# A change to a kernel

A Trainium2 kernel in Tile for eight cores. Each change is traced through the code before it is run; then its result is given, and at the end why.

## The inputs

From the reference program:

~~~python
D_MODEL = 1024
BATCH = 1
SEQ = 2048
DEPTH = 1
HEAD_DIM = 64
CONV_HEADS = 6
CONV_DIM = CONV_HEADS * HEAD_DIM
FOURIER_HEADS = 4
FOURIER_DIM = FOURIER_HEADS * HEAD_DIM
POOL_WINDOWS = (2, 4, 8, 16)
POOL_GROUPS = len(POOL_WINDOWS)
POOL_GROUP_DIM = 96
POOL_DIM = POOL_GROUPS * POOL_GROUP_DIM
MIX_DIM = CONV_DIM + FOURIER_DIM + POOL_DIM
IN_PROJ_DIM = 3 * CONV_DIM + FOURIER_DIM + POOL_DIM
CONV_WIDTH = 3
D_FF = ((8 * D_MODEL // 3 + 255) // 256) * 256
EPS = 1e-6
kernel_name = "hybrid_conv_fourier_pool_encoder"
_drawn_inputs = setup_float32
def setup_float32(seed: int = 0) -> dict:
    key = jax.random.key(0)
    ks = jax.random.split(key, 16)
    f32 = jnp.float32
    nrm = lambda k, shape, fan: jax.random.normal(k, shape, f32) * (fan ** -0.5)
    return {
        "x": jax.random.normal(ks[0], (BATCH, SEQ, D_MODEL), f32),
        "g_mix": 1.0 + 0.02 * jax.random.normal(ks[1], (DEPTH, D_MODEL), f32),
        "w_in": nrm(ks[2], (DEPTH, D_MODEL, IN_PROJ_DIM), D_MODEL),
        "w_conv": nrm(ks[3], (DEPTH, CONV_WIDTH, CONV_DIM), CONV_WIDTH),
        "w_fourier": nrm(ks[4], (DEPTH, FOURIER_HEADS, HEAD_DIM, HEAD_DIM), HEAD_DIM),
        "w_pool": nrm(ks[5], (DEPTH, POOL_GROUPS, POOL_GROUP_DIM, POOL_GROUP_DIM), POOL_GROUP_DIM),
        "pool_scale": 1.0 + 0.02 * jax.random.normal(ks[6], (DEPTH, POOL_DIM), f32),
        "w_out": nrm(ks[7], (DEPTH, MIX_DIM, D_MODEL), MIX_DIM),
        "g_ffn": 1.0 + 0.02 * jax.random.normal(ks[8], (DEPTH, D_MODEL), f32),
        "w1": nrm(ks[9], (DEPTH, D_MODEL, D_FF), D_MODEL),
        "w3": nrm(ks[10], (DEPTH, D_MODEL, D_FF), D_MODEL),
        "w2": nrm(ks[11], (DEPTH, D_FF, D_MODEL), D_FF),
        "g_final": 1.0 + 0.02 * jax.random.normal(ks[12], (D_MODEL,), f32),
    }
def setup_float32(seed=0):
    import zlib
    import numpy as np
    out = dict(_drawn_inputs(seed))
    spreads = {}
    factors = {'g_mix': 2.682, 'pool_scale': 19.852, 'g_ffn': 20.891, 'g_final': 24.031}
    for name, (base, spread) in spreads.items():
        noise = np.random.default_rng([zlib.crc32(name.encode()), seed]).standard_normal(out[name].shape)
        drawn = base * np.exp(spread * noise) if base else spread * noise
        out[name] = __import__('jax').numpy.asarray(drawn.astype(out[name].dtype))
    for name, factor in factors.items():
        out[name] = (out[name] * factor).astype(out[name].dtype)
    return out
def setup_inputs():
    return {k: jnp.asarray(v).astype(jnp.bfloat16) for k, v in setup_float32(0).items()}
~~~

## The kernel

This version passes the check below. Lines that stand in the diff are not repeated here, as marked.

~~~python
import numpy as np
import ml_dtypes
# ... lines 3 to 8 stand in the diff
ALU = mybir.AluOpType
S, D, FF = 2048, 1024, 2816
NCORE = 8
ROWS = S // NCORE
EPS = 1e-6
WINS = (2, 4, 8, 16)
HALO = 8
BAND = 136
def input_shard_spec():
    return {}
def _tables():
    bf = ml_dtypes.bfloat16
    s = np.arange(1024)
    dft = np.zeros((NCORE, 128, 8, 512), np.float32)
    for r in range(NCORE):
        for par in range(2):
            k = 256 * r + 2 * np.arange(128) + par
            ph = 2 * np.pi * ((s[:, None] * k[None, :]) % S) / S
            m = np.concatenate([np.cos(ph), np.sin(ph)], 1)
            dft[r, :, :, 256 * par : 256 * par + 256] = m.reshape(8, 128, 256).transpose(1, 0, 2)
    c = np.arange(64)
    th = 2 * np.pi * ((c[:, None] * c[None, :]) % 64) / 64
    nrm = 1.0 / np.sqrt(S * 64.0)
    cs = np.zeros((128, 256), np.float32)
    for h in range(2):
        cs[64 * h : 64 * h + 64, 64 * h : 64 * h + 64] = np.cos(th) * nrm
# ... lines 35 to 44 stand in the diff
            for t in range(256):
                T = 256 * r + t
                lo, hi = max(T - w // 2, 0), min(T + w // 2, S)
                for q in range(lo, hi):
                    full[q - 256 * r + 8, t] = 1.0 / (hi - lo)
# ... lines 50 to 72 stand in the diff
    out = outs[0][0]
# ... lines 74 to 307 stand in the diff
        hT = s2.tile([128, 22, ROWS], BF, name="hT")
        w2t = []
        for j in range(11):
# ... lines 311 to 347 stand in the diff
~~~

## The check

Each version is built for the chip and then run in the instruction-level simulator with its race detector on. The run must end, and the outputs must be finite and agree with the reference within bounds. A version can fail by a data race, a semaphore race, a deadlock, NaN or inf, wrong values, a read of memory that it has not written, or a refusal by the build. The simulator fills memory that was never written with NaN and refuses most reads of bytes that still belong to an earlier tile. Tile gives a tile its slot at its first write; tiles of one tag take their slots in the order in which the code first writes them, while other ready work may be reordered; a deadlock over slots is found when the kernel is built. The race detector takes semaphore waits and drains, with what follows from them, as order. Queue order serves between TensorE's matmuls and transposes, except in the row-tile case below; on another engine it does not order a compute instruction's write after an earlier compute instruction's read, whatever the distance. It also counts as data races, when nothing orders them, two engines on one PSUM bank and 32-partition quadrant, reads included; two matmuls from different row tiles of one tiling mode into one bank and quadrant; and two Pool instructions in which different Q7 cores both read or both write the same 16 partitions, the cores being counted from each operand's start partition. A wait on an engine's compute instruction covers its earlier compute instructions. Most reads of SBUF or PSUM bytes last written under another tensor's name are refused, padding included.

## Change 1, to the kernel above

~~~diff
--- before.py
+++ after.py
@@ -3,6 +3,7 @@
 import concourse.bass as bass
 import concourse.tile as tile
 from concourse import mybir
+from concourse.replica_groups import get_cc_xor_peer_info
 BF = mybir.dt.bfloat16
 F32 = mybir.dt.float32
 AF = mybir.ActivationFunctionType
@@ -35,10 +36,10 @@
         cs[64 * h : 64 * h + 64, 128 + 64 * h : 128 + 64 * h + 64] = -np.sin(th) * nrm
     small = np.concatenate([np.eye(128, dtype=np.float32), cs], 1)
     band = np.zeros((NCORE, 128, 4, 2, BAND), np.float32)
-    bandh = np.zeros((NCORE, 16, 4, 256), np.float32)
-    mask = np.ones((NCORE, 16, 1), np.float32)
-    mask[0, :8] = 0
-    mask[7, 8:] = 0
+    bandh = np.zeros((NCORE, 16, 1032), np.float32)
+    bandh[:, :, 1024] = 1.0
+    bandh[0, :8, 1024] = 0.0
+    bandh[7, 8:, 1024] = 0.0
     for r in range(NCORE):
         for g, w in enumerate(WINS):
             full = np.zeros((272, 256), np.float32)
@@ -50,23 +51,23 @@
                 full[t + 8, t] -= 1.0
             band[r, :, g, 0] = full[8:136, 0:BAND]
             band[r, :, g, 1] = full[136:264, 256 - BAND :]
-            bandh[r, 0:8, g] = full[0:8]
-            bandh[r, 8:16, g] = full[264:272]
+            bandh[r, 0:8, 256 * g : 256 * g + 256] = full[0:8]
+            bandh[r, 8:16, 256 * g : 256 * g + 256] = full[264:272]
     return (
         dft.reshape(NCORE * 128, 4096).astype(bf),
         small.astype(bf),
+        np.tile(np.eye(64, dtype=np.float32), (2, 2)),
         band.reshape(NCORE * 128, 8 * BAND).astype(bf),
-        bandh.reshape(NCORE * 16, 1024).astype(bf),
-        mask.reshape(NCORE * 16, 1),
+        bandh.reshape(NCORE * 16, 1032).astype(bf),
     )
 def kernel(tc: tile.TileContext, ins: dict, outs: list) -> None:
     nc = tc.nc
-    dft_np, small_np, band_np, bandh_np, mask_np = _tables()
+    dft_np, small_np, comb_np, band_np, bandh_np = _tables()
     dft_d = nc.inline_tensor(dft_np, name="dft_tab")
     small_d = nc.inline_tensor(small_np, name="small_tab")
+    comb_d = nc.inline_tensor(comb_np, name="comb_tab")
     band_d = nc.inline_tensor(band_np, name="band_tab")
     bandh_d = nc.inline_tensor(bandh_np, name="bandh_tab")
-    mask_d = nc.inline_tensor(mask_np, name="mask_tab")
     x = ins["x"][0]
     w_in, w_out = ins["w_in"][0], ins["w_out"][0]
     w1, w3, w2 = ins["w1"][0], ins["w3"][0], ins["w2"][0]
@@ -74,234 +75,299 @@
     pid = nc.partition_id()
     groups = [list(range(NCORE))]
     mm = nc.tensor.matmul
+    V, A, G = nc.vector, nc.scalar, nc.gpsimd
+    def after(inst, dep, sync=True):
+        cls = mybir.DependencyClass.Sync if sync else mybir.DependencyClass.NoSync
+        tc.add_manual_dep(
+            inst.ins, dep.ins.name, mybir.DependencyInfo(cls, mybir.DependencyReason.DATA), reason="order"
+        )
     with (
         tc.sbuf_pool(name="keep", bufs=1) as keep,
         tc.sbuf_pool(name="wff", bufs=1) as wff,
         tc.psum_pool(name="ps", bufs=8) as pp,
+        tc.manual_schedule(engines={mybir.EngineType.PE, mybir.EngineType.SP}),
     ):
         def bank(name="bank"):
             return pp.tile([128, 512], F32, name=name, tag="bank")
-        xs = keep.tile([128, 2, D], BF, name="xs")
-        x1 = keep.tile([128, 2, D], F32, name="x1")
+        x1b = keep.tile([128, 2, D], BF, name="x1b")
         xnT2 = keep.tile([128, 8, ROWS], BF, name="xnT2")
-        small = keep.tile([128, 384], BF, name="small")
-        ident = small[:, 0:128]
+        ident = keep.tile([128, 128], BF, name="ident")
+        comb = keep.tile([128, 128], F32, name="comb")
         prm = keep.tile([128, 32], F32, name="prm")
         gfin = keep.tile([128, D], BF, name="gfin")
-        st = keep.tile([128, 32], F32, name="st")
+        gfin2 = keep.tile([128, 512], BF, name="gfin2")
+        st = keep.tile([128, 40], F32, name="st")
         neghalf = keep.tile([128, 1], F32, name="neghalf")
-        diag = keep.tile([128, 6, 128], BF, name="diag")
+        diag = keep.tile([128, 2, 128], BF, name="diag")
         def rstd(dst, ss, n=128):
-            nc.gpsimd.tensor_scalar(dst, ss, EPS, None, ALU.add)
-            nc.gpsimd.tensor_tensor(dst, dst, neghalf[:n, :], ALU.pow)
+            V.tensor_scalar(ss, ss, EPS, None, ALU.add)
+            G.tensor_tensor(dst, ss, neghalf[:n, :], ALU.pow)
         s1cm = tc.sbuf_pool(name="stage1", bufs=1)
         s1 = s1cm.__enter__()
+        warm = s1.tile([128, 512], BF, name="warm", tag="wb1")
+        V.memset(warm[:], 0.0)
+        V.memset(neghalf[:], -0.5)
+        ones = s1.tile([128, 128], F32, name="ones")
+        V.memset(ones[:], 1.0)
+        xs = s1.tile([128, 2, D], BF, name="xs")
+        xh = s1.tile([16, D], BF, name="xh")
+        prow = s1.tile([8, 128], BF, name="prow")
+        prow2 = s1.tile([17, 128], BF, name="prow2")
+        pscr = s1.tile([4, 96], BF, name="pscr")
+        bandh = s1.tile([16, 1032], BF, name="bandh")
+        A.dma_start(ident[:], small_d[:, 0:128])
+        A.dma_start(prow[:], ins["g_mix"].rearrange("o (k p) -> (o k) p", p=128))
         for t in range(2):
             nc.sync.dma_start(xs[:, t, :], x[bass.ds(pid * ROWS + 128 * t, 128), :])
-        xh = s1.tile([16, D], BF, name="xh")
-        maskt = s1.tile([16, 1], F32, name="maskt")
-        prow = s1.tile([25, 128], BF, name="prow")
-        pscr = s1.tile([4, 96], BF, name="pscr")
-        nc.scalar.dma_start(small[:], small_d[:, :])
-        nc.scalar.dma_start(prow[0:8, :], ins["g_mix"].rearrange("o (k p) -> (o k) p", p=128))
-        nc.scalar.dma_start(prow[8:16, :], ins["g_ffn"].rearrange("o (k p) -> (o k) p", p=128))
-        nc.scalar.dma_start(prow[16:25, :], ins["w_conv"][0].rearrange("w (k p) -> (w k) p", p=128))
-        nc.scalar.dma_start(pscr[:], ins["pool_scale"].rearrange("o (k p) -> (o k) p", p=96))
+        A.dma_start(xh[0:8, :], x[bass.ds(((pid + 7) % 8) * ROWS + 248, 8), :])
+        A.dma_start(xh[8:16, :], x[bass.ds(((pid + 1) % 8) * ROWS, 8), :])
+        A.dma_start(bandh[:], bandh_d[bass.ds(pid * 16, 16), :])
         wf = s1.tile([128, 8, 256], BF, name="wf", tag="wf")
         wp = s1.tile([128, 8, 384], BF, name="wp")
-        wb = s1.tile([128, 8, 1152], BF, name="wb")
+        wbt = [s1.tile([128, 8, 384], BF, name=f"wb{i}", tag=f"wb{i}") for i in range(3)]
         w_in_v = w_in.rearrange("(k p) n -> p k n", p=128)
         nc.sync.dma_start(wf[:], w_in_v[:, :, 1152:1408])
-        nc.scalar.dma_start(xh[0:8, :], x[bass.ds(((pid + 7) % 8) * ROWS + 248, 8), :])
-        nc.scalar.dma_start(xh[8:16, :], x[bass.ds(((pid + 1) % 8) * ROWS, 8), :])
-        nc.scalar.dma_start(maskt[:], mask_d[bass.ds(pid * 16, 16), :])
-        nc.sync.dma_start(wb[:, :, 384:1152], w_in_v[:, :, 384:1152])
-        nc.sync.dma_start(wb[:, :, 0:384], w_in_v[:, :, 0:384])
         nc.sync.dma_start(wp[:], w_in_v[:, :, 1408:1792])
-        dft = s1.tile([128, 8, 512], BF, name="dft")
-        nc.sync.dma_start(dft[:], dft_d[bass.ds(pid * 128, 128), :].rearrange("p (k n) -> p k n", n=512))
         band = s1.tile([128, 4, 2, BAND], BF, name="band")
-        bandh = s1.tile([16, 4, 256], BF, name="bandh")
-        nc.scalar.dma_start(
+        nc.sync.dma_start(
             band[:], band_d[bass.ds(pid * 128, 128), :].rearrange("p (g a b) -> p g a b", g=4, a=2)
         )
-        nc.scalar.dma_start(bandh[:], bandh_d[bass.ds(pid * 16, 16), :].rearrange("p (g b) -> p g b", g=4))
+        nc.sync.dma_start(wbt[1][:], w_in_v[:, :, 384:768])
         wpl = s1.tile([96, 4, 96], BF, name="wpl")
-        nc.scalar.dma_start(wpl[:], ins["w_pool"][0].rearrange("g d e -> d g e"))
+        nc.sync.dma_start(wpl[:], ins["w_pool"][0].rearrange("g d e -> d g e"))
+        nc.sync.dma_start(prow2[0:8, :], ins["g_ffn"].rearrange("o (k p) -> (o k) p", p=128))
+        nc.sync.dma_start(prow2[8:17, :], ins["w_conv"][0].rearrange("w (k p) -> (w k) p", p=128))
+        nc.sync.dma_start(pscr[:], ins["pool_scale"].rearrange("o (k p) -> (o k) p", p=96))
+        nc.sync.dma_start(wbt[2][:], w_in_v[:, :, 768:1152])
         wfb = s1.tile([128, 2, 128], BF, name="wfb")
-        nc.vector.memset(wfb[:], 0.0)
-        for c in range(2):
-            for h in range(2):
-                nc.scalar.dma_start(
-                    wfb[64 * h : 64 * h + 64, c, 64 * h : 64 * h + 64], ins["w_fourier"][0, 2 * c + h]
+        G.memset(wfb[:], 0.0)
+        wfv = ins["w_fourier"][0].rearrange("(c h) d e -> h d c e", h=2)
+        for h in range(2):
+            nc.sync.dma_start(wfb[64 * h : 64 * h + 64, :, 64 * h : 64 * h + 64], wfv[h])
+        nc.sync.dma_start(wbt[0][:], w_in_v[:, :, 0:384])
+        cs = s1.tile([128, 256], BF, name="cs")
+        nc.sync.dma_start(cs[:], small_d[:, 128:384])
+        nc.sync.dma_start(comb[:], comb_d[:, :])
+        wb_ = bank()
+        for i in range(8):
+            mm(wb_[:], warm[:, 0:128], warm[:], start=True, stop=True)
+        pt = bank()
+        mm(pt[:, 0:8], prow[:], ident[0:8, 0:8], start=True, stop=True)
+        V.tensor_copy(prm[:, 0:8], pt[:, 0:8])
+        xnT = s1.tile([128, 8, 272], BF, name="xnT")
+        xhT = s1.tile([128, 8, 16], BF, name="xhT")
+        junk = s1.tile([128, D], BF, name="junk")
+        dg = s1.tile([128, 2, 128], F32, name="dg")
+        dgh = s1.tile([16, 16], F32, name="dgh")
+        for t in range(2):
+            A.activation(junk[:], xs[:, t, :], AF.Square, scale=1.0 / 32, accum_out=st[:, t : t + 1])
+            rstd(st[:, 4 + t : 5 + t], st[:, t : t + 1])
+            V.tensor_scalar(dg[:, t, :], ident[:], st[:, 4 + t : 5 + t], None, ALU.mult)
+            for q in range(2):
+                b = bank()
+                for i in range(4):
+                    k = 4 * q + i
+                    mm(b[:, 128 * i : 128 * i + 128], xs[:, t, 128 * k : 128 * k + 128], ident[:], start=True, stop=True)
+                V.tensor_tensor(
+                    xnT[:, 4 * q : 4 * q + 4, 8 + 128 * t : 136 + 128 * t],
+                    b[:].rearrange("p (k n) -> p k n", n=128),
+                    prm[:, 4 * q : 4 * q + 4].unsqueeze(2).to_broadcast([128, 4, 128]),
+                    ALU.mult,
                 )
+        A.activation(junk[0:16, :], xh[:], AF.Square, scale=1.0 / 32, accum_out=st[0:16, 2:3])
+        rstd(st[0:16, 6:7], st[0:16, 2:3], 16)
+        V.tensor_scalar(st[0:16, 7:8], st[0:16, 6:7], bandh[:, 1024:1025], None, ALU.mult)
+        V.tensor_scalar(dgh[:], ident[0:16, 0:16], st[0:16, 7:8], None, ALU.mult)
+        b = bank()
+        for k in range(8):
+            mm(b[:, 16 * k : 16 * k + 16], xh[:, 128 * k : 128 * k + 128], ident[0:16, 0:16], start=True, stop=True)
+        V.tensor_tensor(
+            xhT[:],
+            b[:, 0:128].rearrange("p (k n) -> p k n", n=16),
+            prm[:, 0:8].unsqueeze(2).to_broadcast([128, 8, 16]),
+            ALU.mult,
+        )
+        G.tensor_copy(xnT[:, :, 0:8], xhT[:, :, 0:8])
+        G.tensor_copy(xnT[:, :, 264:272], xhT[:, :, 8:16])
+        U = s1.tile([128, 2, 256], BF, name="U")
+        every = s1.tile([128, 8, 512], BF, name="every")
+        for t in range(2):
+            b = bank()
+            for k in range(8):
+                mm(b[:, 0:256], xnT[:, k, 8 + 128 * t : 136 + 128 * t], wf[:, k, :], start=k == 0, stop=k == 7)
+            V.tensor_scalar(U[:, t, :], b[:, 0:256], st[:, 4 + t : 5 + t], None, ALU.mult)
+        with tc.collective(replica_groups=groups, shared_outs=[every[:]], sems=1) as cc:
+            cc.remote_dma_broadcast_einops(
+                every[:], U[:].rearrange("p a b -> p (a b)"), remote_sem=cc.sems[0], repeat="R p f -> S p R f"
+            )
+            cc.wait_inc(cc.sems[0], 16, acquire=[every[:]])
+        rb = s1.tile([128, 2, 272], F32, name="rb")
+        b = bank()
+        mm(b[:, 256:272], ones[0:16, :], dgh[:], start=True, stop=True)
+        for t in range(2):
+            mm(b[:, 128 * t : 128 * t + 128], ones[:], dg[:, t, :], start=True, stop=True)
+        A.copy(rb[:, 0, 8:264], b[:, 0:256])
+        A.copy(rb[:, 0, 0:8], b[:, 256:264])
+        A.copy(rb[:, 0, 264:272], b[:, 264:272])
+        A.activation(rb[:, 1, :], rb[:, 0, :], AF.Square)
+        upr = s1.tile([128, 2, 384], BF, name="upr")
+        uph = s1.tile([16, 384], BF, name="uph")
+        for t in range(2):
+            b = bank()
+            for k in range(8):
+                mm(b[:, 0:384], xnT[:, k, 8 + 128 * t : 136 + 128 * t], wp[:, k, :], start=k == 0, stop=k == 7)
+            hold = A.activation(upr[:, t, :], b[:, 0:384], AF.Copy, scale=st[:, 4 + t : 5 + t])
+        b = bank()
+        for k in range(8):
+            mm(b[0:16, 0:384], xhT[:, k, :], wp[:, k, :], start=k == 0, stop=k == 7)
+        A.activation(uph[:], b[0:16, 0:384], AF.Copy, scale=st[0:16, 7:8])
+        dft = s1.tile([128, 8, 512], BF, name="dft")
+        d = nc.sync.dma_start(dft[:], dft_d[bass.ds(pid * 128, 128), :].rearrange("p (k n) -> p k n", n=512))
+        after(d, hold)
         wo = s1.tile([128, 5, D], BF, name="wo")
         wop = s1.tile([96, 4, D], BF, name="wop")
         nc.sync.dma_start(wo[:], w_out[0:640, :].rearrange("(k p) n -> p k n", p=128))
         nc.sync.dma_start(wop[:], w_out[640:1024, :].rearrange("(k p) n -> p k n", p=96))
-        nc.scalar.dma_start(gfin[:], ins["g_final"][:].partition_broadcast(128))
         w1t, w3t = [], []
         w1v = w1.rearrange("(k p) n -> p k n", p=128)
         w3v = w3.rearrange("(k p) n -> p k n", p=128)
         for j in range(11):
             a = wff.tile([128, 8, 256], BF, name=f"w1_{j}", offset=8192 * j)
-            b = wff.tile([128, 8, 256], BF, name=f"w3_{j}", offset=8192 * j + 4096)
+            c = wff.tile([128, 8, 256], BF, name=f"w3_{j}", offset=8192 * j + 4096)
             nc.sync.dma_start(a[:], w1v[:, :, 256 * j : 256 * j + 256])
-            nc.sync.dma_start(b[:], w3v[:, :, 256 * j : 256 * j + 256])
+            nc.sync.dma_start(c[:], w3v[:, :, 256 * j : 256 * j + 256])
             w1t.append(a)
-            w3t.append(b)
-        nc.vector.memset(neghalf[:], -0.5)
-        junk = s1.tile([128, D], BF, name="junk")
+            w3t.append(c)
+        nc.sync.dma_start(gfin[:], ins["g_final"][:].partition_broadcast(128))
+        for h in range(2):
+            nc.sync.dma_start(gfin2[64 * h : 64 * h + 64, :], ins["g_final"][512 * h : 512 * h + 512].partition_broadcast(64))
+        poolT = s1.tile([96, 4, ROWS], BF, name="poolT")
+        yc = s1.tile([96, 4, ROWS], BF, name="yc")
+        for g in range(4):
+            b = bank()
+            sl = slice(96 * g, 96 * g + 96)
+            mm(b[0:96, 0:BAND], upr[:, 0, sl], band[:, g, 0, :], start=True, stop=False, skip_group_check=True)
+            mm(b[0:96, 256 - BAND : 256], upr[:, 1, sl], band[:, g, 1, :], start=False, stop=False, skip_group_check=True)
+            mm(b[0:96, 0:256], uph[:, sl], bandh[:, 256 * g : 256 * g + 256], start=False, stop=True, skip_group_check=True)
+            A.copy(poolT[:, g, :], b[0:96, 0:256])
+        ya = s1.tile([128, 3, ROWS], BF, name="ya")
+        def proj(w, c, lo, n):
+            b = bank()
+            for k in range(8):
+                mm(b[:, 0:n], w[:, k, 128 * c : 128 * c + 128], xnT[:, k, lo : lo + n], start=k == 0, stop=k == 7)
+            return b
+        csbs, t0s = [], []
+        for c in range(3):
+            b = proj(wbt[1], c, 7, 258)
+            csb = s1.tile([128, 258], F32, name="csb", bufs=3)
+            V.tensor_tensor(csb[:], b[:, 0:258], rb[:, 1, 7:265], ALU.mult)
+            csbs.append(csb)
         pt = bank()
-        mm(pt[:, 0:25], prow[:], ident[0:25, 0:25], start=True, stop=True)
+        mm(pt[:, 0:17], prow2[:], ident[0:17, 0:17], start=True, stop=True)
         mm(pt[0:96, 32:36], pscr[:], ident[0:4, 0:4], start=True, stop=True)
-        nc.vector.tensor_copy(prm[:, 0:25], pt[:, 0:25])
-        nc.vector.tensor_copy(prm[0:96, 25:29], pt[0:96, 32:36])
-        xnT = s1.tile([128, 8, 272], BF, name="xnT")
-        xhT = s1.tile([128, 8, 16], BF, name="xhT")
-        for t in range(2):
-            nc.scalar.activation(junk[:], xs[:, t, :], AF.Square, scale=1.0 / 32, accum_out=st[:, t : t + 1])
-            rstd(st[:, 4 + t : 5 + t], st[:, t : t + 1])
-            nc.vector.tensor_scalar(diag[:, t, :], ident, st[:, 4 + t : 5 + t], None, ALU.mult)
+        V.tensor_copy(prm[:, 8:25], pt[:, 0:17])
+        V.tensor_copy(prm[0:96, 25:29], pt[0:96, 32:36])
+        for g in range(4):
+            b = bank()
+            mm(b[0:96, 0:256], wpl[:, g, :], poolT[:, g, :], start=True, stop=True)
+            A.activation(yc[:, g, :], b[0:96, 0:256], AF.Copy, scale=prm[0:96, 25 + g : 26 + g])
+        for c in range(3):
+            b = proj(wbt[2], c, 7, 258)
+            u = s1.tile([128, 258], F32, name="u", bufs=2)
+            t0 = s1.tile([128, 256], F32, name="t0", bufs=3)
+            V.tensor_tensor(u[:], csbs[c][:], b[:, 0:258], ALU.mult)
+            A.activation(t0[:], u[:, 0:256], AF.Copy, scale=prm[:, 16 + c : 17 + c])
+            V.scalar_tensor_tensor(t0[:], u[:, 1:257], prm[:, 19 + c : 20 + c], t0[:], ALU.mult, ALU.add)
+            V.scalar_tensor_tensor(t0[:], u[:, 2:258], prm[:, 22 + c : 23 + c], t0[:], ALU.mult, ALU.add)
+            t0s.append(t0)
+        Mcs = s1.tile([128, 2, 2, 128], BF, name="Mcs")
+        for c in range(2):
+            b = bank()
+            for i in range(2):
+                mm(b[:, 128 * i : 128 * i + 128], cs[:, 128 * i : 128 * i + 128], wfb[:, c, :], start=True, stop=True)
+            A.copy(Mcs[:, c, :, :], b[:, 0:256].rearrange("p (i n) -> p i n", n=128))
+        for c in range(3):
+            b = proj(wbt[0], c, 8, 256)
+            V.tensor_tensor(t0s[c][:], t0s[c][:], rb[:, 0, 8:264], ALU.mult)
+            V.tensor_tensor(ya[:, c, :], t0s[c][:], b[:, 0:256], ALU.mult)
+        Up = s1.tile([128, 4, 512], BF, name="Up", tag="wf")
+        Um = s1.tile([128, 4, 512], BF, name="Um", tag="wb1")
+        for i in range(2):
+            sl = slice(2 * i, 2 * i + 2)
+            V.tensor_tensor(Up[:, sl], every[:, 2 * i : 2 * i + 2, :], every[:, 4 + 2 * i : 6 + 2 * i, :], ALU.add)
+        for i in range(2):
+            sl = slice(2 * i, 2 * i + 2)
+            V.tensor_tensor(Um[:, sl], every[:, 2 * i : 2 * i + 2, :], every[:, 4 + 2 * i : 6 + 2 * i, :], ALU.subtract)
+        yb = s1.tile([128, 2, ROWS], BF, name="yb")
+        PQ = [s1.tile([128, 2, 128, 2], BF, name=f"PQ{c}") for c in range(2)]
+        for par, src in enumerate((Up, Um)):
+            for c in range(2):
+                b = bank()
+                for kt in range(8):
+                    o = (kt % 2) * 256 + 128 * c
+                    mm(
+                        b[:, 0:256],
+                        src[:, kt // 2, o : o + 128],
+                        dft[:, kt, 256 * par : 256 * par + 256],
+                        start=kt == 0,
+                        stop=kt == 7,
+                    )
+                A.copy(PQ[c][:, :, :, par], b[:, 0:256].rearrange("p (i n) -> p i n", n=128))
+        def terms(t, n):
+            rs, ns = slice(128 * t, 128 * t + 128), slice(512 * n, 512 * n + 512)
+            r = [(ya[:, c, rs], wo[:, c, ns]) for c in range(3)]
+            r += [(yc[:, g, rs], wop[:, g, ns]) for g in range(4)]
+            return r + [(yb[:, c, rs], wo[:, 3 + c, ns]) for c in range(2)]
+        def run(b, tm, i0, i1):
+            for i in range(i0, i1):
+                mm(b[:], tm[i][0], tm[i][1], start=i == 0, stop=i == len(tm) - 1)
+        def fourier_out():
+            for c in range(2):
+                b = bank()
+                for i in range(2):
+                    mm(b[:, 0:256], Mcs[:, c, i, :], PQ[c][:, i].rearrange("p a b -> p (a b)"), start=i == 0, stop=i == 1)
+                A.copy(yb[:, c, :], b[:, 0:256])
+        def resid(b, t, n):
+            ns = slice(512 * n, 512 * n + 512)
+            V.tensor_tensor(x1b[:, t, ns], b[:], xs[:, t, ns], ALU.add)
+            A.activation(
+                junk[:, 0:512], x1b[:, t, ns], AF.Square, scale=1.0 / 32, accum_out=st[:, 8 + 2 * t + n : 9 + 2 * t + n]
+            )
+        def norm2(t):
+            V.tensor_scalar(st[:, 12 + t : 13 + t], st[:, 8 + 2 * t : 9 + 2 * t], st[:, 9 + 2 * t : 10 + 2 * t], EPS, ALU.add, ALU.add)
+            G.tensor_tensor(st[:, 14 + t : 15 + t], st[:, 12 + t : 13 + t], neghalf[:], ALU.pow)
+            V.tensor_scalar(diag[:, t, :], ident[:], st[:, 14 + t : 15 + t], None, ALU.mult)
+        def trans2(t):
             for q in range(2):
                 b = bank()
                 for i in range(4):
                     k = 4 * q + i
-                    mm(b[:, 128 * i : 128 * i + 128], xs[:, t, 128 * k : 128 * k + 128], diag[:, t, :], start=True, stop=True)
-                nc.vector.tensor_tensor(
-                    xnT[:, 4 * q : 4 * q + 4, 8 + 128 * t : 136 + 128 * t],
-                    b[:].rearrange("p (k n) -> p k n", n=128),
-                    prm[:, 4 * q : 4 * q + 4].unsqueeze(2).to_broadcast([128, 4, 128]),
-                    ALU.mult,
-                )
-        U = s1.tile([128, 2, 256], BF, name="U")
-        every = s1.tile([128, 8, 512], BF, name="every")
-        for t in range(2):
-            b = bank()
-            for k in range(8):
-                mm(b[:, 0:256], xnT[:, k, 8 + 128 * t : 136 + 128 * t], wf[:, k, :], start=k == 0, stop=k == 7)
-            nc.vector.tensor_copy(U[:, t, :], b[:, 0:256])
-        with tc.collective(replica_groups=groups, shared_outs=[every[:]], sems=1) as cc:
-            inc = cc.remote_dma_broadcast_einops(
-                every[:], U[:].rearrange("p a b -> p (a b)"), remote_sem=cc.sems[0], repeat="R p f -> S p R f"
-            )
-            cc.wait_inc(cc.sems[0], 16, acquire=[every[:]])
-        nc.scalar.activation(junk[0:16, :], xh[:], AF.Square, scale=1.0 / 32, accum_out=st[0:16, 2:3])
-        rstd(st[0:16, 6:7], st[0:16, 2:3], 16)
-        nc.vector.tensor_scalar(diag[0:16, 2, 0:16], ident[0:16, 0:16], st[0:16, 6:7], maskt[:], ALU.mult, ALU.mult)
-        b = bank()
-        for k in range(8):
-            mm(b[:, 16 * k : 16 * k + 16], xh[:, 128 * k : 128 * k + 128], diag[0:16, 2, 0:16], start=True, stop=True)
-        nc.vector.tensor_tensor(
-            xhT[:],
-            b[:, 0:128].rearrange("p (k n) -> p k n", n=16),
-            prm[:, 0:8].unsqueeze(2).to_broadcast([128, 8, 16]),
-            ALU.mult,
-        )
-        nc.gpsimd.tensor_copy(xnT[:, :, 0:8], xhT[:, :, 0:8])
-        nc.gpsimd.tensor_copy(xnT[:, :, 264:272], xhT[:, :, 8:16])
-        ya = s1.tile([128, 3, ROWS], BF, name="ya")
-        for c in range(3):
-            pc, ph, pb = bank(), bank(), bank()
-            for p_, off, lo, n in ((pc, 384, 7, 258), (ph, 768, 7, 258), (pb, 0, 8, 256)):
-                for k in range(8):
-                    mm(
-                        p_[:, 0:n],
-                        wb[:, k, off + 128 * c : off + 128 * c + 128],
-                        xnT[:, k, lo : lo + n],
-                        start=k == 0,
-                        stop=k == 7,
-                    )
-            csb = s1.tile([128, 258], F32, name="csb", bufs=2)
-            u = s1.tile([128, 258], F32, name="u", bufs=2)
-            t0 = s1.tile([128, 256], F32, name="t0", bufs=2)
-            nc.scalar.copy(csb[:], pc[:, 0:258])
-            nc.vector.tensor_tensor(u[:], csb[:], ph[:, 0:258], ALU.mult)
-            nc.vector.tensor_scalar(t0[:], u[:, 0:256], prm[:, 16 + c : 17 + c], None, ALU.mult)
-            nc.vector.scalar_tensor_tensor(t0[:], u[:, 1:257], prm[:, 19 + c : 20 + c], t0[:], ALU.mult, ALU.add)
-            nc.vector.scalar_tensor_tensor(t0[:], u[:, 2:258], prm[:, 22 + c : 23 + c], t0[:], ALU.mult, ALU.add)
-            nc.vector.tensor_tensor(ya[:, c, :], t0[:], pb[:, 0:256], ALU.mult)
-        upr = s1.tile([128, 2, 384], BF, name="upr")
-        uph = s1.tile([16, 384], BF, name="uph")
-        for t in range(2):
-            b = bank()
-            for k in range(8):
-                mm(b[:, 0:384], xnT[:, k, 8 + 128 * t : 136 + 128 * t], wp[:, k, :], start=k == 0, stop=k == 7)
-            nc.scalar.copy(upr[:, t, :], b[:, 0:384])
-        b = bank()
-        for k in range(8):
-            mm(b[0:16, 0:384], xhT[:, k, :], wp[:, k, :], start=k == 0, stop=k == 7)
-        nc.scalar.copy(uph[:], b[0:16, 0:384])
-        poolT = s1.tile([96, 4, ROWS], BF, name="poolT")
-        yc = s1.tile([96, 4, ROWS], BF, name="yc")
-        for g in range(4):
-            b = bank()
-            sl = slice(96 * g, 96 * g + 96)
-            mm(b[0:96, 0:256], uph[:, sl], bandh[:, g, :], start=True, stop=False)
-            mm(b[0:96, 0:BAND], upr[:, 0, sl], band[:, g, 0, :], start=False, stop=False)
-            mm(b[0:96, 256 - BAND : 256], upr[:, 1, sl], band[:, g, 1, :], start=False, stop=True)
-            nc.scalar.copy(poolT[:, g, :], b[0:96, 0:256])
-            b2 = bank()
-            mm(b2[0:96, 0:256], wpl[:, g, :], poolT[:, g, :], start=True, stop=True)
-            nc.vector.tensor_scalar(yc[:, g, :], b2[0:96, 0:256], prm[0:96, 25 + g : 26 + g], None, ALU.mult)
-        Mcs = s1.tile([128, 2, 2, 128], BF, name="Mcs")
-        for c in range(2):
-            b = bank()
-            for i in range(2):
-                mm(b[:, 128 * i : 128 * i + 128], small[:, 128 + 128 * i : 256 + 128 * i], wfb[:, c, :], start=True, stop=True)
-            nc.scalar.copy(Mcs[:, c, :, :], b[:, 0:256].rearrange("p (i n) -> p i n", n=128))
-        Up = s1.tile([128, 4, 512], BF, name="Up", tag="wf")
-        Um = s1.tile([128, 4, 512], BF, name="Um")
-        nc.vector.tensor_tensor(Up[:], every[:, 0:4, :], every[:, 4:8, :], ALU.add)
-        nc.vector.tensor_tensor(Um[:], every[:, 0:4, :], every[:, 4:8, :], ALU.subtract)
-        yb = s1.tile([128, 2, ROWS], BF, name="yb")
-        for c in range(2):
-            PQ = s1.tile([128, 2, 128, 2], BF, name=f"PQ{c}")
-            for par, src in enumerate((Up, Um)):
-                b = bank()
-                for kt in range(8):
-                    mm(
-                        b[:, 0:256],
-                        src[:, kt // 2, (kt % 2) * 256 + 128 * c : (kt % 2) * 256 + 128 * c + 128],
-                        dft[:, kt, 256 * par : 256 * par + 256],
-                        start=kt == 0,
-                        stop=kt == 7,
-                    )
-                nc.scalar.copy(PQ[:, :, :, par], b[:, 0:256].rearrange("p (i n) -> p i n", n=128))
-            b = bank()
-            for i in range(2):
-                mm(b[:, 0:256], Mcs[:, c, i, :], PQ[:, i].rearrange("p a b -> p (a b)"), start=i == 0, stop=i == 1)
-            nc.scalar.copy(yb[:, c, :], b[:, 0:256])
-        x1b = s1.tile([128, 4, 512], BF, name="x1b", tag="Um")[:].rearrange("p (t n) c -> p t (n c)", t=2)
-        for t in range(2):
-            rs = slice(128 * t, 128 * t + 128)
-            for n in range(2):
-                b = bank()
-                ns = slice(512 * n, 512 * n + 512)
-                terms = [(ya[:, c, rs], wo[:, c, ns]) for c in range(3)]
-                terms += [(yc[:, g, rs], wop[:, g, ns]) for g in range(4)]
-                terms += [(yb[:, c, rs], wo[:, 3 + c, ns]) for c in range(2)]
-                for i, (l, r) in enumerate(terms):
-                    mm(b[:], l, r, start=i == 0, stop=i == len(terms) - 1)
-                nc.vector.tensor_tensor(x1[:, t, ns], b[:], xs[:, t, ns], ALU.add)
-                nc.scalar.activation(
-                    junk[:, 0:512], x1[:, t, ns], AF.Square, scale=1.0 / 32, accum_out=st[:, 8 + 2 * t + n : 9 + 2 * t + n]
-                )
-                nc.gpsimd.tensor_copy(x1b[:, t, ns], x1[:, t, ns])
-            nc.vector.tensor_tensor(st[:, 12 + t : 13 + t], st[:, 8 + 2 * t : 9 + 2 * t], st[:, 9 + 2 * t : 10 + 2 * t], ALU.add)
-            rstd(st[:, 14 + t : 15 + t], st[:, 12 + t : 13 + t])
-            nc.vector.tensor_scalar(diag[:, 3 + t, :], ident, st[:, 14 + t : 15 + t], None, ALU.mult)
-            for q in range(2):
-                b = bank()
-                for i in range(4):
-                    k = 4 * q + i
-                    mm(b[:, 128 * i : 128 * i + 128], x1b[:, t, 128 * k : 128 * k + 128], diag[:, 3 + t, :], start=True, stop=True)
-                nc.vector.tensor_tensor(
+                    mm(b[:, 128 * i : 128 * i + 128], x1b[:, t, 128 * k : 128 * k + 128], diag[:, t, :], start=True, stop=True)
+                V.tensor_tensor(
                     xnT2[:, 4 * q : 4 * q + 4, 128 * t : 128 + 128 * t],
                     b[:].rearrange("p (k n) -> p k n", n=128),
                     prm[:, 8 + 4 * q : 12 + 4 * q].unsqueeze(2).to_broadcast([128, 4, 128]),
                     ALU.mult,
                 )
+        T = {(t, n): terms(t, n) for t in range(2) for n in range(2)}
+        b00, b01 = bank(), bank()
+        run(b00, T[0, 0], 0, 7)
+        fourier_out()
+        run(b01, T[0, 1], 0, 7)
+        run(b00, T[0, 0], 7, 9)
+        resid(b00, 0, 0)
+        run(b01, T[0, 1], 7, 9)
+        resid(b01, 0, 1)
+        norm2(0)
+        b10 = bank()
+        run(b10, T[1, 0], 0, 9)
+        resid(b10, 1, 0)
+        b11 = bank()
+        run(b11, T[1, 1], 0, 5)
+        trans2(0)
+        run(b11, T[1, 1], 5, 9)
+        resid(b11, 1, 1)
+        norm2(1)
         s1cm.__exit__(None, None, None)
         s2cm = tc.sbuf_pool(name="stage2", bufs=1, reuse_waits="tile")
         s2 = s2cm.__enter__()
@@ -311,37 +377,85 @@
             a = s2.tile([128, 2, D], BF, name=f"w2_{j}")
             nc.sync.dma_start(a[:], w2[256 * j : 256 * j + 256, :].rearrange("(k p) n -> p k n", p=128))
             w2t.append(a)
-        for f in range(22):
+        def up(f, r0, n):
             b = bank()
             j, o = f // 2, 128 * (f % 2)
             for i, w in enumerate((w1t, w3t)):
                 for k in range(8):
-                    mm(b[:, 256 * i : 256 * i + 256], w[j][:, k, o : o + 128], xnT2[:, k, :], start=k == 0, stop=k == 7)
+                    mm(b[:, 256 * i : 256 * i + n], w[j][:, k, o : o + 128], xnT2[:, k, r0 : r0 + n], start=k == 0, stop=k == 7)
             sg = s2.tile([128, 256], F32, name="sg", bufs=3)
-            nc.scalar.activation(sg[:], b[:, 0:256], AF.Silu)
-            nc.vector.tensor_tensor(hT[:, f, :], sg[:], b[:, 256:512], ALU.mult)
+            A.activation(sg[:, 0:n], b[:, 0:n], AF.Silu)
+            V.tensor_tensor(hT[:, f, r0 : r0 + n], sg[:, 0:n], b[:, 256 : 256 + n], ALU.mult)
+        NF = 4
+        for f in range(NF):
+            up(f, 0, 128)
+        trans2(1)
+        up(NF, 0, 128)
+        for f in range(NF + 1):
+            up(f, 128, 128)
+        for f in range(NF + 1, 22):
+            up(f, 0, 256)
         junk2 = s2.tile([128, D], BF, name="junk2")
-        ob = s2.tile([128, 2, D], BF, name="ob")
-        fin = [wff.tile([128, 8, D], BF, name=f"fin{t}", offset=16384 * t) for t in range(2)]
-        outv = out.rearrange("(r t p) n -> t p r n", t=2, p=128)
-        for t in range(2):
-            rs = slice(128 * t, 128 * t + 128)
-            for n in range(2):
-                ns = slice(512 * n, 512 * n + 512)
-                b = bank()
-                for f in range(22):
-                    mm(b[:], hT[:, f, rs], w2t[f // 2][:, f % 2, ns], start=f == 0, stop=f == 21)
-                nc.vector.tensor_tensor(x1[:, t, ns], b[:], x1[:, t, ns], ALU.add)
-                nc.scalar.activation(
-                    junk2[:, 0:512], x1[:, t, ns], AF.Square, scale=1.0 / 32, accum_out=st[:, 16 + 2 * t + n : 17 + 2 * t + n]
-                )
-            nc.vector.tensor_tensor(st[:, 20 + t : 21 + t], st[:, 16 + 2 * t : 17 + 2 * t], st[:, 17 + 2 * t : 18 + 2 * t], ALU.add)
-            rstd(st[:, 22 + t : 23 + t], st[:, 20 + t : 21 + t])
-            nc.vector.scalar_tensor_tensor(ob[:, t, :], x1[:, t, :], st[:, 22 + t : 23 + t], gfin[:], ALU.mult, ALU.mult)
-            with tc.collective(replica_groups=groups, shared_outs=[fin[t][:]], sems=1) as cc:
-                cc.remote_dma_broadcast_einops(
-                    fin[t][:], ob[:, t, :], remote_sem=cc.sems[0], repeat="R p f -> S p R f"
-                )
-                cc.wait_inc(cc.sems[0], 16, acquire=[fin[t][:]])
-            nc.sync.dma_start(outv[t], fin[t][:])
+        def gather(dst, src):
+            with tc.collective(replica_groups=groups, shared_outs=[dst[:]], sems=1) as cc:
+                for arm in tc.SwitchCoreId([mybir.EngineType.Pool]):
+                    base = arm.logical - arm.logical % 8
+                    rank = arm.logical % 8
+                    peer = get_cc_xor_peer_info(arm.logical, rank, node_id_4=arm.node_id_4)
+                    cc.remote_dma(
+                        dst[:, rank, :],
+                        src,
+                        remote_sem=cc.sems[0],
+                        pid=peer.peer_pid,
+                        routing_id=peer.peer_routing_id,
+                        dma_engine_mask=peer.peer_dma_mask,
+                    )
+                    if rank == 0:
+                        total = sum(
+                            bin(get_cc_xor_peer_info(base + r, r, node_id_4=arm.node_id_4).peer_dma_mask).count("1")
+                            for r in range(8)
+                        )
+                        cc.wait_inc(cc.sems[0], total, acquire=[dst[:]])
+        ob = s2.tile([128, D], BF, name="ob")
+        x2 = s2.tile([128, D], F32, name="x2")
+        fin0 = wff.tile([128, 8, D], BF, name="fin0", offset=0)
+        for n in range(2):
+            ns = slice(512 * n, 512 * n + 512)
+            b = bank()
+            for f in range(22):
+                mm(b[:], hT[:, f, 0:128], w2t[f // 2][:, f % 2, ns], start=f == 0, stop=f == 21)
+            V.tensor_tensor(x2[:, ns], b[:], x1b[:, 0, ns], ALU.add)
+            A.activation(junk2[:, 0:512], x2[:, ns], AF.Square, scale=1.0 / 32, accum_out=st[:, 16 + n : 17 + n])
+        V.tensor_scalar(st[:, 18:19], st[:, 16:17], st[:, 17:18], EPS, ALU.add, ALU.add)
+        G.tensor_tensor(st[:, 19:20], st[:, 18:19], neghalf[:], ALU.pow)
+        V.scalar_tensor_tensor(ob[:], x2[:], st[:, 19:20], gfin[:], ALU.mult, ALU.mult)
+        gather(fin0, ob[:])
+        outv = out.rearrange("(r q) n -> q r n", r=8)
+        nc.sync.dma_start(outv[0:128], fin0[:])
+        for a in range(2):
+            r0 = 128 + 64 * a
+            b = bank()
+            for f in range(22):
+                for h in range(2):
+                    mm(
+                        b[64 * h : 64 * h + 64, :],
+                        hT[:, f, r0 : r0 + 64],
+                        w2t[f // 2][:, f % 2, 512 * h : 512 * h + 512],
+                        start=f == 0,
+                        stop=False,
+                    )
+            for h in range(2):
+                mm(b[64 * h : 64 * h + 64, :], ident[:, 64 * a : 64 * a + 64], x1b[:, 1, 512 * h : 512 * h + 512], start=False, stop=True)
+            c0 = 20 + 4 * a
+            A.activation(junk2[:, 0:512], b[:], AF.Square, scale=1.0 / 32, accum_out=st[:, c0 : c0 + 1])
+            pc = bank()
+            mm(pc[:, 0:1], comb[:], st[:, c0 : c0 + 1], start=True, stop=True)
+            V.tensor_scalar(st[:, c0 + 1 : c0 + 2], pc[:, 0:1], EPS, None, ALU.add)
+            G.tensor_tensor(st[:, c0 + 2 : c0 + 3], st[:, c0 + 1 : c0 + 2], neghalf[:], ALU.pow)
+            oba = s2.tile([128, 512], BF, name=f"oba{a}")
+            V.scalar_tensor_tensor(oba[:], b[:], st[:, c0 + 2 : c0 + 3], gfin2[:], ALU.mult, ALU.mult)
+            fin = wff.tile([128, 8, 512], BF, name=f"fin1{a}", offset=16384 + 8192 * a)
+            gather(fin, oba[:])
+            for h in range(2):
+                nc.sync.dma_start(outv[r0 : r0 + 64, :, 512 * h : 512 * h + 512], fin[64 * h : 64 * h + 64])
         s2cm.__exit__(None, None, None)
~~~

### Trace

1. The hunks in order.
   - Import of `get_cc_xor_peer_info`.
   - Tables: `mask` folds into column 1024 of a 1032-wide `bandh`; new `comb` (128x128 fp32).
   - Pools: PE and SP become manually scheduled; `x1` fp32 becomes `x1b` bf16; `ident`, `comb` and `gfin2` are new; `st` has 40 columns.
   - Stage 1: DMA order; tag `wb1` shared by `warm`, `wbt[1]` and `Um`; rstd moved from the transpose to later scales (`dg`, `dgh`, `rb`).
   - Pool, conv and Fourier reordered; the output projection split by `run`.
   - Stage 2: `up` on row halves, `gather` to rank 0 in place of broadcasts, a last half packed in column halves.

2. Is the delayed normalization still correct? `xnT` is now x·g, transposed through `ident`. Fourier scales `U` by `st[:, 4 + t]`, pool scales `upr` the same way and `uph` by `st[0:16, 7:8]`, which is rstd times the mask. For conv, `ones.T @ dg` gives rstd along the free axis in every partition. `csb` takes rb squared, `u` multiplies in the other projection, and `t0s[c]` takes one more `rb[:, 0, 8:264]`: three factors for three projections. Halo columns 256:264 go to `rb` 0:8 and 264:272 to 264:272, with the mask inside `dgh`. The algebra agrees.

3. Are the scalars legal? `bandh[:, 1024:1025]` is a bf16 pointer scalar beside fp32 data. The Trainium skill's Vector engine page allows a [P, 1] operand at its own dtype, and there is only one in that instruction. All start at partition 0, so no quadrant differs.

4. Parameters: `prow` gives `prm[:, 0:8]`; `prow2` (8 + 9 = 17 rows) gives columns 8:25, so conv taps are 16+c, 19+c and 22+c as read; pool scales fill 25:29. Each copy precedes its readers, so no unwritten column is read.

5. Does the new pool accumulation lose a partial sum? The first matmul starts on columns 0:136 and clears the bank's bits. The second, without start, adds on 120:136 and overwrites 136:256. The third adds `uph` on 0:256. Every column has its bit set by then, which is the PSUM page's one-first_mm idiom. K=16 and K=128 outputs share the bank, but they are not two row tiles of one tiling mode, and TensorE order serves.

6. Slots and deadlock.
   - `wb1`: `warm` is read by eight matmuls, then the SP load of `wbt[1]` may start, and `Um` waits for the three `proj(wbt[1], ...)` groups. None of those matmuls needs a later SP load.
   - `dft` waits for `hold`, the `upr` activation at t=1, which needs `wp`, an earlier SP load, and `xnT`.
   - Pool matmuls need `band` and `wpl`, both before `dft`.
   - `csb` and `t0` have three slots for three live tiles; `u` has two and is freed each trip.
   - In the tail `b00`, `b01` and two Fourier banks are live, under eight. SP reaches the w2 loads after w1, w3 and the gfin loads, and they wait for earlier users of the stage 1 bytes, which need no later SP load. No cycle appears.

7. Space per partition. `keep`: 4096+4096+256+512+128+2048+1024+160+4+512 = 12836. `wff`: 90112. Stage 1: weights, inputs and tables to `cs`, 42064; `xnT` through `every`, 16960; `rb`, `upr`, `uph`, `dft`, `wo`, `wop`, 31104; `poolT` to `PQ`, 17960; together 108088. The sum is 211036 against about 208 KiB, and rounding to 32 bytes adds under 200. The old version summed to about 212600. It fits.

8. Fourier: `Up` in two parts takes every[0:2]+every[4:6], then [2:4]+[6:8], the same pairs as before. `PQ0` and `PQ1` are separate tiles, both filled before `fourier_out`. `terms` has nine entries; `run` 0..7 then 7..9 starts at 0 and stops at 8, with `b00` and `b01` in separate banks.

9. FFN halves: f=0..3 on rows 0:128, `trans2(1)`, f=4 rows 0:128, f=0..4 rows 128:256, f=5..21 all rows. Every f of `hT` is covered, and rows 128 of `xnT2` are read only after `trans2(1)`. In a bank the w3 start clears bits after the w1 group has ended, so data stay. `trans2(1)` runs after stage 1 is closed but touches only `keep` tiles and banks.

10. Packed last half, a=0: `b[0:64]` and `b[64:128]` open groups in one bank but in different quadrants, which the PSUM page calls independent. K is 128 in both, so there is one row tile. The `ident[:, 64*a : ...]` matmul adds rows of `x1b[:, 1]` to the right half. `comb` sums partitions p and p+64, giving the whole row's mean square in both halves; `gfin2` holds g_final by halves. ScalarE's read of `b` is finished before VectorE's by the chain st, comb matmul, add, pow. For a=1, `c0` is 24 and the last column 26, inside 40.

11. `gather`: each arm sends to `logical` xor `rank`, which is the base core, into `dst[:, rank, :]`. Eight slices fill rank 0's tile, and rank 0 waits for the sum of eight mask counts on one semaphore, so the wait is met only by all of them. `fin0` covers bytes 0:16384 of `wff`, `fin10` 16384:24576, `fin11` 24576:32768, disjoint. `shared_outs` names the buffer whose earlier w1/w3 readers must end before peers write.

12. What do cores 1 to 7 read? `nc.sync.dma_start(outv[0:128], fin0[:])` stands outside the arms, and those cores receive nothing in `fin0`; the bytes there were last loaded as `w1_0`. Such a read would be refused if the check sees it as stale on those cores. The `acquire` sits only in the rank 0 arm. Whether `shared_outs` hands the bytes over on every core, and whether outputs of other cores are compared, is not in the printed lines. This stays open as a possible G, with no order or value fault on core 0.

13. Shapes at the end: `outv` is q r n; [64, 8, 512] matches `fin[64h:64h+64]`, and `outv[0:128]` matches `fin0`. All 256 rows of each rank are written once.

14. Weighing: arithmetic, slots, space and banks close. The riskiest access is the store from `fin0`, closed on rank 0 by `cc.wait_inc(cc.sems[0], total, acquire=[dst[:]])` and left open on the others. With the result gathered deliberately on rank 0 and nothing else failing, a pass is the more likely forecast, with G the main alternative.

Verdict before the run: it passes the check (chance of passing: 62 in 100).

### Result

The version read memory that it had not written, or went out of bounds.

~~~text
concourse.bass_interp.WorkerFailure: Worker process crashed during simulation: 8 (exit code 1)
Worker 8 raised RuntimeError: Attempt to read data for sbuf tensor fin0_1219 (id: 128) accessed memory that's potentially conflicting with
- w1_0_307 (line 235, id: 46)
- w3_0_308 (line 236, id: 47)
- w1_1_311 (line 235, id: 48)
- w3_1_312 (line 236, 
~~~

## Trying a fix

Step 12 found it: `fin0_1219` is the tile stored by `nc.sync.dma_start(outv[0:128], fin0[:])` on every core, while `gather` fills it on rank 0 only. `w1_0` and its neighbours, ids 46 to 48, still own those bytes elsewhere. The stores from `fin` have the same slip.

~~~diff
--- before.py
+++ after.py
@@ -397,5 +397,6 @@
             up(f, 0, 256)
         junk2 = s2.tile([128, D], BF, name="junk2")
-        def gather(dst, src):
+        outv = out.rearrange("(r q) n -> q r n", r=8)
+        def gather(dst, src, stores):
             with tc.collective(replica_groups=groups, shared_outs=[dst[:]], sems=1) as cc:
                 for arm in tc.SwitchCoreId([mybir.EngineType.Pool]):
@@ -417,4 +418,6 @@
                         )
                         cc.wait_inc(cc.sems[0], total, acquire=[dst[:]])
+                        for o, i in stores:
+                            G.dma_start(o, i)
         ob = s2.tile([128, D], BF, name="ob")
         x2 = s2.tile([128, D], F32, name="x2")
@@ -430,7 +433,5 @@
         G.tensor_tensor(st[:, 19:20], st[:, 18:19], neghalf[:], ALU.pow)
         V.scalar_tensor_tensor(ob[:], x2[:], st[:, 19:20], gfin[:], ALU.mult, ALU.mult)
-        gather(fin0, ob[:])
-        outv = out.rearrange("(r q) n -> q r n", r=8)
-        nc.sync.dma_start(outv[0:128], fin0[:])
+        gather(fin0, ob[:], [(outv[0:128], fin0[:])])
         for a in range(2):
             r0 = 128 + 64 * a
@@ -456,6 +457,8 @@
             V.scalar_tensor_tensor(oba[:], b[:], st[:, c0 + 2 : c0 + 3], gfin2[:], ALU.mult, ALU.mult)
             fin = wff.tile([128, 8, 512], BF, name=f"fin1{a}", offset=16384 + 8192 * a)
-            gather(fin, oba[:])
-            for h in range(2):
-                nc.sync.dma_start(outv[r0 : r0 + 64, :, 512 * h : 512 * h + 512], fin[64 * h : 64 * h + 64])
+            gather(
+                fin,
+                oba[:],
+                [(outv[r0 : r0 + 64, :, 512 * h : 512 * h + 512], fin[64 * h : 64 * h + 64]) for h in range(2)],
+            )
         s2cm.__exit__(None, None, None)
~~~

The stores now stand in the rank 0 arm after `cc.wait_inc`, so they wait for that arm's count and no other core reads an unfilled tile. Pool issues them, since the switch covers Pool only. No space or count of the gather changes. The risks are a local DMA inside the collective's arm and a comparison of the outputs of cores 1 to 7, which are now left unwritten. Neither is settled by the printed lines. Chance of passing: 52 in 100.

The patched version failed with a semaphore race.

~~~text
concourse.bass_interp.WorkerRaceCondition: Worker process crashed during simulation: 1 (exit code 1)
Worker 1 raised bass_rust.SemaphoreRace: Pool (I-1280) waits for semaphore $255 monotonic_255 >= 32, which can be met by core 0 (I-1273) (incremented it to 18), core 6 (I-1273) (incremented it to 20), core 5 (I-1273) (incremented it to 22), core 2 (I-1273) (incremented it to 24), core 1 (I-1273) (incremented it to 26), core 4 (I-1273) (incremented it to 28), core 3 (I-1273) (incremented it to 30), core 7 (I-1273) (incremented it to 32) and also by core 6 (I-1273) (incremented it to 20), core 5 (I-1273) (incremented it to 22), core 2 (I-1273) (incremented it to 24), core 1 (I-1273) (incremented [cut]
~~~

### A second try, on top of the first

The first fault no longer shows; the first patch fell short. Pool (I-1280) waits for semaphore $255 >= 32. Eight senders at I-1273 add 2 each, 18 to 32, above the 16 left, likely by `every`. The message gives a second set that starts at core 6, without core 0, and is cut. The missing counts likely come from a later gather: nothing orders its counts on this semaphore after the wait or after the counted increments. The custom push in `gather` also leaves cores 1 to 7 without data. A repair has to supply both an exchange that passes over this semaphore and a filled tile on every storing core. The broadcast of the earlier kernel did both, so only `gather`'s body and the place of the stores change.

~~~diff
--- before.py
+++ after.py
@@ -398,26 +398,8 @@
         junk2 = s2.tile([128, D], BF, name="junk2")
         outv = out.rearrange("(r q) n -> q r n", r=8)
-        def gather(dst, src, stores):
+        def gather(dst, src):
             with tc.collective(replica_groups=groups, shared_outs=[dst[:]], sems=1) as cc:
-                for arm in tc.SwitchCoreId([mybir.EngineType.Pool]):
-                    base = arm.logical - arm.logical % 8
-                    rank = arm.logical % 8
-                    peer = get_cc_xor_peer_info(arm.logical, rank, node_id_4=arm.node_id_4)
-                    cc.remote_dma(
-                        dst[:, rank, :],
-                        src,
-                        remote_sem=cc.sems[0],
-                        pid=peer.peer_pid,
-                        routing_id=peer.peer_routing_id,
-                        dma_engine_mask=peer.peer_dma_mask,
-                    )
-                    if rank == 0:
-                        total = sum(
-                            bin(get_cc_xor_peer_info(base + r, r, node_id_4=arm.node_id_4).peer_dma_mask).count("1")
-                            for r in range(8)
-                        )
-                        cc.wait_inc(cc.sems[0], total, acquire=[dst[:]])
-                        for o, i in stores:
-                            G.dma_start(o, i)
+                cc.remote_dma_broadcast_einops(dst[:], src, remote_sem=cc.sems[0], repeat="R p f -> S p R f")
+                cc.wait_inc(cc.sems[0], 16, acquire=[dst[:]])
         ob = s2.tile([128, D], BF, name="ob")
         x2 = s2.tile([128, D], F32, name="x2")
@@ -433,5 +415,6 @@
         G.tensor_tensor(st[:, 19:20], st[:, 18:19], neghalf[:], ALU.pow)
         V.scalar_tensor_tensor(ob[:], x2[:], st[:, 19:20], gfin[:], ALU.mult, ALU.mult)
-        gather(fin0, ob[:], [(outv[0:128], fin0[:])])
+        gather(fin0, ob[:])
+        nc.sync.dma_start(outv[0:128], fin0[:])
         for a in range(2):
             r0 = 128 + 64 * a
@@ -457,8 +440,6 @@
             V.scalar_tensor_tensor(oba[:], b[:], st[:, c0 + 2 : c0 + 3], gfin2[:], ALU.mult, ALU.mult)
             fin = wff.tile([128, 8, 512], BF, name=f"fin1{a}", offset=16384 + 8192 * a)
-            gather(
-                fin,
-                oba[:],
-                [(outv[r0 : r0 + 64, :, 512 * h : 512 * h + 512], fin[64 * h : 64 * h + 64]) for h in range(2)],
-            )
+            gather(fin, oba[:])
+            for h in range(2):
+                nc.sync.dma_start(outv[r0 : r0 + 64, :, 512 * h : 512 * h + 512], fin[64 * h : 64 * h + 64])
         s2cm.__exit__(None, None, None)
~~~

Each core receives eight slices, 2 counts from each sender and 16 in all, before it stores, so no core reads old weights and every output is whole. Two such broadcasts in a row over `wff` passed in the earlier kernel. Here three follow one another, and a race between the last two remains possible, as does a fault in the packed half that the first stop hid. The delayed scales and the split last half stay. Chance of passing: 76 in 100.

The patched version passed the check.

The run shows that the broadcast ends both the refusal and the race in the check; filling the tiles on every core accounts for the refusal alone. The patched version was not run on a chip. The patch ends both faults by giving up the gather to rank 0, and leaves the import `get_cc_xor_peer_info` unused. Why the broadcasts do not race was not tested alone.

## Why change 1 failed

The rule that decides the refusal comes from the check's text: most reads of SBUF or PSUM bytes last written under another tensor's name are refused. `wait_inc` writes nothing, so it can give no core a filled tile. Before the change the broadcast wrote every slice of each `fin` tile on all eight cores, and each core's store waited for its own 16 counts.

The race has a rule of its own. For a wait that counts increments up to at least a count, another core's increment that it did not count is safe only when ordered after the wait, or after the increments that it counted. All three gathers of the change ask for `sems=1` and count on `cc.sems[0]`. If they also raise `$255`, as the first patched run suggests, a peer's count there for a later gather needs such an order.

On a chip the ranks that receive nothing would likely store finite stale weights into their own `out`. The printed runs do not show whether that output is compared. Not run on a chip.

The trace in hindsight. Step 12 reached the first fault and then left it open: "Whether `shared_outs` hands the bytes over on every core, and whether outputs of other cores are compared, is not in the printed lines." The second question was beside the point, because the refusal is raised at the read, before any comparison. The first assumed that naming a buffer might count as writing it. The check's own sentence and the one destination per arm in `gather` were enough for G. Step 14 then turned "deliberately on rank 0" into a reason to pass.

Step 12 also named only `w1_0`; four tiles of 4096 bytes lie under the 16384 bytes of `fin0`. Step 11 said that the wait "is met only by all of them". That holds, but the step left out the semaphore `$255`, on which the run of the first try reported a semaphore race. `wait_inc` holds that core's later accesses to `dst`. Step 12's "no order or value fault on core 0" rests on the same omission: the first try kept the exchange, and its race is on core 0, over a wait on `$255`. The "`logical` xor `rank`" of step 11 rests on a function whose body is not printed. The sums of step 7 recount to 211036 and stand.

To carry over. When an exchange no longer sends to every core, check on each core left out who writes the destination tile, under its own name, before any read of it that this core runs; and check what orders the next exchange's counts on the same semaphore after the wait or after the increments that it counts.
